# A change to a kernel

A Trainium2 kernel in Tile for eight cores. Each change is traced through the code before it is run; then its result is given, and at the end why.

## The inputs

From the reference program:

~~~python
D_MODEL = 1024
BATCH = 1
SEQ = 256
DEPTH = 2
GRID_W = 64
CTX_LEN = 256
N_MIXERS = 3
N_MOD = 6
EPS = 1e-6
S5_GROUP = 16
S5_GROUPS = D_MODEL // S5_GROUP
S5_STATE = 64
N_DIRS = 2
DT_MIN = 1e-3
DT_MAX = 1e-1
POOL_WINDOWS = (2, 4, 8, 16)
POOL_GROUPS = len(POOL_WINDOWS)
POOL_WIDTH = D_MODEL // POOL_GROUPS
FNET_GROUPS = 4
FNET_WIDTH = D_MODEL // FNET_GROUPS
D_FF = 2816
N_EXPERTS = 8
TOP_K = 2
D_FF_EXPERT = 3584
N_S5_LAYERS = (DEPTH - 1) // N_MIXERS + 1
N_POOL_LAYERS = (DEPTH - 2) // N_MIXERS + 1
N_FNET_LAYERS = (DEPTH - 3) // N_MIXERS + 1
N_DENSE_LAYERS = (DEPTH + 1) // 2
N_MOE_LAYERS = DEPTH // 2
kernel_name = "hybrid_s5_pool_fourier_moe_dit"
~~~

The reference program's inputs, by name, type and shape, before any split over the cores:

~~~text
x: bfloat16 [1, 256, 1024]
c: bfloat16 [1, 1024]
ctx: bfloat16 [1, 256, 1024]
c_ctx: bfloat16 [1024]
ada_w: bfloat16 [2, 1024, 6144]
ada_b: bfloat16 [2, 6144]
norm_mix: bfloat16 [2, 1024]
norm_ffn: bfloat16 [2, 1024]
norm_final: bfloat16 [1024]
s5_lambda_re: bfloat16 [1, 2, 64, 64]
s5_lambda_im: bfloat16 [1, 2, 64, 64]
s5_log_step: bfloat16 [1, 2, 64]
s5_b_re: bfloat16 [1, 2, 64, 64, 16]
s5_b_im: bfloat16 [1, 2, 64, 64, 16]
s5_c_re: bfloat16 [1, 2, 64, 16, 64]
s5_c_im: bfloat16 [1, 2, 64, 16, 64]
s5_d: bfloat16 [1, 1024]
s5_glu_w: bfloat16 [1, 1024, 1024]
s5_glu_b: bfloat16 [1, 1024]
pool_w: bfloat16 [1, 4, 256, 256]
pool_b: bfloat16 [1, 1024]
pool_scale: bfloat16 [1, 1024]
fnet_w: bfloat16 [0, 1024, 1024]
fnet_b: bfloat16 [0, 1024]
ffn_w_gate: bfloat16 [1, 1024, 2816]
ffn_w_up: bfloat16 [1, 1024, 2816]
ffn_w_down: bfloat16 [1, 2816, 1024]
moe_router: bfloat16 [1, 1024, 8]
moe_w_gate: bfloat16 [1, 8, 1024, 3584]
moe_w_up: bfloat16 [1, 8, 1024, 3584]
moe_w_down: bfloat16 [1, 8, 3584, 1024]
~~~

## The kernel

This version passes the check below. Parts that the changes do not touch are left out, as marked.

~~~python
import contextlib
import numpy as np
import ml_dtypes
import concourse.bass as bass
from concourse import mybir
DBG = None
BF = mybir.dt.bfloat16
F32 = mybir.dt.float32
ALU = mybir.AluOpType
ACTF = mybir.ActivationFunctionType
S3 = ("core_a", "core_b", "hbm")
EPS = 1e-6
def input_shard_spec():
    g = (None, None, S3)
    return {
        "s5_lambda_re": g + (None,),
        "s5_lambda_im": g + (None,),
        "s5_log_step": g,
        "s5_b_re": g + (None, None),
        "s5_b_im": g + (None, None),
        "s5_c_re": g + (None, None),
        "s5_c_im": g + (None, None),
        "s5_d": (None, S3),
        "s5_glu_w": (None, None, S3),
        "s5_glu_b": (None, S3),
        "ffn_w_gate": (None, None, S3),
        "ffn_w_up": (None, None, S3),
        "ffn_w_down": (None, S3, None),
        "moe_w_gate": (None, S3, None, None),
        "moe_w_up": (None, S3, None, None),
        "moe_w_down": (None, S3, None, None),
    }
def _consts():
    kk = np.tile(np.concatenate([7.0 - np.arange(8), [1.0, 8.0, 0.5], 8.0 * np.arange(64)]), (128, 1))
    kk[64:, 0:8] = np.arange(8)
    f32 = np.ascontiguousarray(kk.astype(np.float32))
    iota = np.tile(np.arange(256), (128, 1))
    ident = np.eye(128)
    sel = np.zeros((128, 2, 64))
    for blk in range(2):
        for c in range(32):
            for sh in range(2):
                sel[blk * 64 + c * 2 + sh, sh, blk * 32 + c] = 1
    pools = []
    for win in (2, 4, 8, 16):
        m = np.zeros((64, 64))
        for t in range(64):
            lo, hi = max(t - win // 2, 0), min(t + win // 2, 64)
            m[t, lo:hi] = 1.0 / (hi - lo)
            m[t, t] -= 1.0
        b = np.zeros((128, 128))
        b[:64, :64] = m.T
        b[64:, 64:] = m.T
        pools.append(b)
    tri = np.triu(np.ones((128, 128)), 1)
    ones = np.ones((128, 128))
    raw = np.zeros((128, 152), dtype=ml_dtypes.bfloat16)
    raw[:, 0:150] = f32.view(ml_dtypes.bfloat16)
    bf = np.concatenate([ident, sel.reshape(128, 128)] + pools + [tri, ones, iota], axis=1).astype(ml_dtypes.bfloat16)
    bf = np.concatenate([raw, bf], axis=1)
    shift = np.zeros((128, 480))
    for k in range(128):
        shift[k, k + 112] = 1
        shift[k, 352 + 112 + k % 16] = 1
    return np.ascontiguousarray(bf), shift.astype(ml_dtypes.bfloat16)
def kernel(tc, ins, outs):
    nc = tc.nc
    V, A, PL, T, SP = nc.vector, nc.scalar, nc.gpsimd, nc.tensor, nc.sync
    out = outs[0]
    dep = mybir.DependencyInfo(mybir.DependencyClass.Sync, mybir.DependencyReason.DATA)
    def after(i, m):
        tc.add_manual_dep(i.ins, m.ins.name, dep, reason="pace")
        return i
    def dump(name, ap):
        if DBG is None:
            return
        t = nc.dram_tensor("dbg_" + name, list(ap.shape), ap.dtype, kind="Internal")
        DBG[name] = "dbg_" + name
        SP.dma_start(out=t[:] if len(ap.shape) == 1 else t[:], in_=ap)
    pid_sp = SP.partition_id()
    pid_v = V.partition_id()
    pid_p = PL.partition_id()
    cb_np, cs_np = _consts()
    cb_d = nc.inline_tensor(cb_np, name="cst_bf16")
    m4_d = nc.inline_tensor(np.ascontiguousarray(np.tile(np.eye(32), (4, 4)).astype(np.float32)), name="cst_m4")
# ... lines 86 to 93 left out
    ):
        def psa(shape=(128, 512), dt=F32):
            return PSA.tile(list(shape), dt, name="pa", tag="pa")
        def psb(shape=(128, 1024), dt=F32):
            return PSB.tile(list(shape), dt, name="pb", tag="pb")
        cur = {"A": 57344, "B": 114688, "G": 43008, "W": 28672}
        def ralloc(reg, shape, dt, name):
            n = int(np.prod(shape[1:])) * (4 if dt == F32 else 2)
            t = R.tile(list(shape), dt, name=name, tag=name, offset=cur[reg])
            cur[reg] += (n + 31) // 32 * 32
            lim = {"A": 114688, "B": 172032, "G": 57344, "W": 43008}[reg]
            assert cur[reg] <= lim, (name, cur[reg])
            return t
        def ct(shape, dt, name, off):
            return C.tile(list(shape), dt, name=name, tag=name, offset=off)
        def pt(shape, dt, name):
            return P.tile(list(shape), dt, name=name, tag=name)
        RB0 = RBP.tile([128, 2048], BF, name="RB0")
        RB1 = RBP.tile([128, 2048], BF, name="RB1")
        adag = RBP.tile([128, 8, 18], F32, name="adag")
# ... lines 114 to 116 left out
        iota = cb[:, 1024:1280]
        ident = cb[:, 0:128]
        sel = cb[:, 128:256].rearrange("p (s c) -> p s c", s=2)
        poolm = cb[:, 256:768].rearrange("p (w c) -> p w c", w=4)
        tri = cb[:, 768:896]
        ones = cb[:, 896:1024]
        es = contextlib.ExitStack()
        cc = es.enter_context(tc.collective(replica_groups=[list(range(8))], shared_outs=[RB0[:], RB1[:], adag[:]], sems=11))
        def ag(dst, src, i, pat, rearr=False):
            kw = {"rearrange": pat} if rearr else {"repeat": pat}
            inc = cc.remote_dma_broadcast_einops(dst, src, remote_sem=cc.sems[i], **kw)
            return cc.wait_inc(cc.sems[i], inc, acquire=[dst])
        ccol = pt([128, 2, 8], BF, "ccol")
        lam = ralloc("G", [8, 2, 128], BF, "lam")
# ... lines 131 to 141 left out
        SP.dma_start(out=lst[:], in_=ins["s5_log_step"][0].rearrange("d g -> g d"))
        SP.dma_start(out=lam[:, 0, :].rearrange("g (d p) -> g d p", d=2), in_=ins["s5_lambda_re"][0].rearrange("d g p -> g d p"))
        SP.dma_start(out=lam[:, 1, :].rearrange("g (d p) -> g d p", d=2), in_=ins["s5_lambda_im"][0].rearrange("d g p -> g d p"))
        A.dma_start(out=cball[:, 0:280], in_=cb_d[:, 0:280])
        A.activation(dum2[:], mhalf[:], ACTF.Exp)
        SP.dma_start(out=ccol[:, 0, :], in_=ins["c_ctx"][:].rearrange("(p k) -> p k", k=8))
        SP.dma_start(out=ccol[:, 1, :], in_=ins["c"][0].rearrange("(p k) -> p k", k=8))
        X = ralloc("B", [128, 4, 1024], BF, "X")
# ... lines 150 to 152 left out
        SP.dma_start(out=X[64:128], in_=ins["x"][0].rearrange("(p s) n -> p s n", s=4))
# ... lines 154 to 156 left out
        awv = [ins["ada_w"][l].rearrange("(p k) n -> p k n", k=8) for l in range(2)]
        SP.dma_start(out=wm[:, :, 0, :], in_=awv[0][:, :, bass.ds(pid_sp * 128, 128)])
        rowt = pt([1, 3, 128], BF, "rowt")
        SP.dma_start(out=rowt[:, 0, :], in_=ins["ada_b"][0:1, bass.ds(pid_sp * 128, 128)])
        SP.dma_start(out=rowt[:, 1, :], in_=ins["ada_b"][0:1, bass.ds(pid_sp * 128 + 1024, 128)])
        SP.dma_start(out=rowt[:, 2, :], in_=ins["norm_mix"][0:1, bass.ds(pid_sp * 128, 128)])
        SP.dma_start(out=wm[:, :, 1, :], in_=awv[0][:, :, bass.ds(pid_sp * 128 + 1024, 128)])
        SP.dma_start(out=cb[:, 128:1024], in_=cb_d[:, 280:1176])
        csh = ralloc("B", [128, 480], BF, "csh")
        SP.dma_start(out=dcolb[:], in_=ins["s5_d"][0].rearrange("(p o) -> p o", o=1))
        AN = (4, 5)
# ... lines 168 to 170 left out
        def lawb(l, h):
            SP.dma_start(out=awb[l][:, 4 * h : 4 * h + 4], in_=awv[l][:, 4 * h : 4 * h + 4, bass.ds(pid_sp * (128 * AN[l]) + (6144 - 1024 * AN[l]), 128 * AN[l])])
        def lvb(l):
            SP.dma_start(out=vr[41 + 4 * l : 45 + 5 * l], in_=ins["ada_b"][l, bass.ds(pid_sp * (128 * AN[l]) + (6144 - 1024 * AN[l]), 128 * AN[l])].rearrange("(t p) -> t p", p=128))
        lawb(0, 0)
        lvb(0)
        lvb(1)
        SP.dma_start(out=vr[0:8], in_=ins["norm_mix"][1].rearrange("(k p) -> k p", p=128))
        lawb(0, 1)
        SP.dma_start(out=vr[8:24], in_=ins["norm_ffn"][:].rearrange("l (k p) -> (l k) p", p=128))
        SP.dma_start(out=vr[24:32], in_=ins["pool_b"][0].rearrange("(k p) -> k p", p=128))
        SP.dma_start(out=vr[32:40], in_=ins["pool_scale"][0].rearrange("(k p) -> k p", p=128))
        SP.dma_start(out=vr[40:41], in_=ins["s5_glu_b"][:])
        lawb(1, 0)
        lawb(1, 1)
        gluw = ct([128, 8, 128], BF, "gluw", 5632)
        SP.dma_start(out=gluw[:], in_=ins["s5_glu_w"][0].rearrange("(k p) n -> p k n", p=128))
        wfg = ralloc("B", [128, 8, 352], BF, "wfg")
        wfu = ralloc("B", [128, 8, 352], BF, "wfu")
        wfd = ralloc("B", [128, 3, 1024], BF, "wfd")
        SP.dma_start(out=wfg[:], in_=ins["ffn_w_gate"][0].rearrange("(k p) n -> p k n", p=128))
        SP.dma_start(out=wfu[:], in_=ins["ffn_w_up"][0].rearrange("(k p) n -> p k n", p=128))
        poolw = pt([128, 8, 256], BF, "poolw")
        SP.dma_start(out=wfd[:, 0:2], in_=ins["ffn_w_down"][0, 0:256].rearrange("(k p) n -> p k n", p=128))
        SP.dma_start(out=wfd[0:96, 2], in_=ins["ffn_w_down"][0, 256:352])
        r9f = pt([128, 8, 8], BF, "r9f")
        gsrc = ins["moe_w_gate"][0, 0].rearrange("(k p) n -> p k n", p=128)
        usrc = ins["moe_w_up"][0, 0].rearrange("(k p) n -> p k n", p=128)
        dsrc = ins["moe_w_down"][0, 0].rearrange("(f p) n -> p f n", p=128)
        wg, wu, wd = [None] * 4, [None] * 4, [None] * 4
        def load_gu(i, up, qs, m=None):
            wl, src, base, nm = (wu, usrc, 57344, "wu%d") if up else (wg, gsrc, 0, "wg%d")
            if wl[i] is None:
                wl[i] = R.tile([128, 8, 896], BF, name=nm % i, tag=nm % i, offset=base + 14336 * i)
            t = wl[i]
            for a_, b_ in qs:
                d_ = SP.dma_start(out=t[:, a_:b_], in_=src[:, a_:b_, 896 * i : 896 * i + 896])
                if m is not None:
                    after(d_, m)
        FULL = ((0, 4), (4, 8))
        def load_d(p):
            t = R.tile([128, 28, 256], BF, name="wd%d" % p, tag="wd%d" % p, offset=114688 + 14336 * p)
            for a_, b_ in ((0, 14), (14, 28)) if p < 3 else ((0, 14), (14, 21), (21, 28)):
                SP.dma_start(out=t[:, a_:b_], in_=dsrc[:, a_:b_, 256 * p : 256 * p + 256])
            wd[p] = t
        def rsq(dst, src, n, shape, E_=PL):
            E_.tensor_scalar(dst, src, 1.0 / n, EPS, ALU.mult, ALU.add)
            PL.tensor_tensor(dst, dst, mhalf[:].to_broadcast(shape), ALU.pow)
        def warm(n, al=psa):
            wt_ = al()
            for _ in range(n):
                T.matmul(wt_[:, 0:512], ident, cb[:, 0:512], start=True, stop=True)
        ms = contextlib.ExitStack()
        ms.enter_context(tc.manual_schedule(engines={mybir.EngineType.PE, mybir.EngineType.Activation, mybir.EngineType.DVE, mybir.EngineType.SP, mybir.EngineType.Pool}))
        zi_ = ralloc("G", [128, 384], BF, "zi_")
        osel = pt([128, 2, 32], BF, "osel")
        PL.memset(zi_[:], 0.0)
        PL.dma_start(out=X[0:64], in_=ins["ctx"][0].rearrange("(p s) n -> p s n", s=4))
        PL.tensor_copy(zi_[:, 128:256], ident)
        PL.tensor_copy(osel[:, 0], zi_[:, bass.ds(pid_p * 32 + 128, 32)])
        PL.tensor_copy(osel[:, 1], zi_[:, bass.ds(pid_p * 32, 32)])
        lstb = ralloc("G", [8, 128], BF, "lstb")
        V.tensor_copy(lstb[:].rearrange("g (d p) -> g d p", d=2), lst[:].unsqueeze(2).to_broadcast([8, 2, 64]))
        pl_ = psa((128, 24), BF)
        for i, s in enumerate((lam[:, 0, :], lam[:, 1, :], lstb[:])):
# ... lines 236 to 241 left out
        def small():
            _n[0] += 1
            return sm[:, _n[0] - 1, :]
        step = small()
        A.activation(step, lt[:, 16:24], ACTF.Exp)
        a_, yb = small(), small()
        V.tensor_tensor(a_, lre, step, ALU.mult)
        V.scalar_tensor_tensor(yb, lim, 1.0 / (2 * np.pi), step, ALU.mult, ALU.mult)
        E = ralloc("G", [128, 8, 10], F32, "E")
        V.tensor_tensor(E[:], a_.unsqueeze(2).to_broadcast([128, 8, 10]), kk[:, 0:10].unsqueeze(1).to_broadcast([128, 8, 10]), ALU.mult)
        A.activation(E[:], E[:], ACTF.Exp)
        th = small()
        A.activation(th, a_, ACTF.Tanh, scale=0.5)
        sct = pt([128, 2, 8], F32, "sct")
        A.activation(sct[:], ccol[:], ACTF.Tanh, scale=0.5)
        MG = 12582912.0
        TPI = 6.283185
# ... lines 259 to 262 left out
        def phase(E_, ph_, pr_, k0, k1):
            n = k1 - k0
            E_.tensor_tensor(ph_[:, 0], yb.unsqueeze(2).to_broadcast([128, 8, n]), kk[:, k0:k1].unsqueeze(1).to_broadcast([128, 8, n]), ALU.mult)
            E_.tensor_scalar(ph_[:, 1], ph_[:, 0], 0.25, None, ALU.add)
            E_.tensor_scalar(pr_[:], ph_[:], MG, -MG, ALU.add, ALU.add)
            E_.tensor_tensor(ph_[:], ph_[:], pr_[:], ALU.subtract)
# ... lines 269 to 271 left out
        with nc.allow_low_precision("sums of at most one nonzero term"):
            V.tensor_reduce(csh[:, 464:480], ident.rearrange("p (a b) -> p b a", b=16), mybir.AxisListType.X, ALU.add)
        sc2 = pt([128, 2, 8], F32, "sc2")
        V.scalar_tensor_tensor(sc2[:], sct[:], 1.0, ccol[:], ALU.add, ALU.mult)
# ... lines 276 to 281 left out
        V.scalar_tensor_tensor(em1, th, 2.0, t0, ALU.mult, ALU.mult)
        nr, t1, t2, t3, t4, l2, kr, ki = [small() for _ in range(8)]
        V.tensor_tensor(l2, lre, lre, ALU.mult)
        V.tensor_tensor(t3, lim, lim, ALU.mult)
# ... lines 286 to 289 left out
        PW = ralloc("G", [128, 2, 8, 9], F32, "PW")
# ... lines 291 to 323 left out
        def bx(t):
            return t.unsqueeze(2).to_broadcast([128, 8, 8, 16])
# ... lines 326 to 375 left out
        CY = ralloc("B", [128, 2, 8, 8, 16], BF, "CY")
# ... lines 377 to 379 left out
        def cy(E_, n1, n2, i):
            E_.tensor_tensor(n1[:], Px[:, 0, :, rev], bx(C1[:, i]), ALU.mult)
            E_.tensor_tensor(n2[:], Px[:, 1, :, rev], bx(C1[:, 1 - i]), ALU.mult)
            E_.tensor_tensor(CY[:, i], n1[:], n2[:], ALU.add if i == 0 else ALU.subtract)
# ... lines 384 to 396 left out
        U = ct([128, 8, 64], BF, "U", 4096)
# ... lines 398 to 405 left out
        def ada_t(pa_, l, t):
            for k in range(8):
                T.matmul(pa_[:, t : t + 1], awb[l][:, k, 128 * t : 128 * t + 128], scb[:, k : k + 1], start=(k == 0), stop=False)
            c_ = 41 + 4 * l + t
            T.matmul(pa_[:, t : t + 1], vr[:], ident[0:50, c_ : c_ + 1], start=False, stop=True)
        def ada_out(pa_, l):
            a_, b_ = (0, 4) if l == 0 else (4, 9)
            i_ = A.activation(adao[:, a_:b_], pa_[:, 0 : b_ - a_], ACTF.Copy)
            ag(adag[:, :, a_:b_], adao[:, a_:b_], 8 * l, "R p f -> S p R f")
            return i_
        K2 = ralloc("W", [128, 2, 128], BF, "K2")
        def k2(d):
            pk = psa((128, 128))
            sl = slice(64 * d, 64 * d + 64)
            for g in range(8):
                o = pk[:, 16 * g : 16 * g + 16]
                T.matmul(o, Bp[sl, 0, g].rearrange("p k h -> p (k h)"), Ct[sl, 0, g], start=(g == 0), stop=False)
                T.matmul(o, Bp[sl, 1, g].rearrange("p k h -> p (k h)"), Ct[sl, 2, g], start=False, stop=(d == 1 and g == 7))
            if d == 0:
                T.matmul(pk[:], csh[:, 352:480], dgd[:], start=False, stop=True)
            return pk
# ... lines 427 to 432 left out
        G = ralloc("A", [128, 2, 8, 64], BF, "G")
        H = [ralloc("W", [128, 8, 32], BF, "H%d" % i) for i in range(2)]
# ... lines 435 to 484 left out
        ada = pt([128, 2, 48], F32, "ada")
        FT = [(0, 128), (128, 128), (256, 96)]
        pYs = [psa((32, 4, 128)) for _ in range(2)]
        pbias = psa((128, 6))
        def bias_mm(i, wt):
            for f, (o, n) in enumerate(FT):
                for k in range(8):
                    T.matmul(pbias[0:n, 3 * i + f : 3 * i + f + 1], wt[:, k, o : o + n], shb[:, 0, k : k + 1], start=(k == 0), stop=(k == 7))
        def pyo(g):
            return pYs[g // 4][:, g % 4, :]
# ... lines 495 to 514 left out
        after(SP.dma_start(out=poolw[:], in_=ins["pool_w"][0].rearrange("g (k p) n -> p (g k) n", p=128)), zi)
        r8 = ralloc("W", [8, 128, 8], BF, "r8")
        after(SP.dma_start(out=r8[:], in_=ins["moe_router"][0].rearrange("(k p) e -> k p e", p=128)), zi)
        after(SP.dma_start(out=cb[:, 1024:1280], in_=cb_d[:, 1176:1432]), zi)
        load_gu(0, False, ((2, 5),), zi)
        wcols = pt([128, 3, 8], F32, "wcols")
# ... lines 521 to 529 left out
        def fold(E_, wt, k):
            if E_ is A:
                A.activation(wt[:, k], wt[:, k], ACTF.Copy, scale=wcols[:, 0, k : k + 1])
            else:
                V.tensor_scalar(wt[:, k], wt[:, k], wcols[:, 0, k : k + 1], None, ALU.mult)
# ... lines 535 to 581 left out
        INV = ct([128, 256], F32, "INV", 14848)
# ... lines 583 to 586 left out
        def gu(f, i, p2):
            o, n = FT[f]
            for k in range(8):
                T.matmul(p2[0:n, i, :], (wfg, wfu)[i][:, k, o : o + n], hall[:, k, :], start=(k == 0), stop=(k == 7))
# ... lines 591 to 593 left out
        for tt in range(2):
# ... lines 595 to 613 left out
        for tt in range(2):
# ... lines 615 to 624 left out
        gus = [C.tile([128, 2, 256], BF, name="gu_%d" % f, tag="gu_%d" % f, offset=(5632, 6656, 18944)[f]) for f in range(3)]
        def e1(f, p_):
            n = FT[f][1]
            V.tensor_tensor(gus[f][0:n], p_[0:n], INV[0:n].unsqueeze(1).to_broadcast([n, 2, 256]), ALU.mult)
            A.activation(gus[f][0:n, 0], gus[f][0:n, 0], ACTF.Silu, bias=bcol[0:n, f : f + 1])
        def e2(f):
            n = FT[f][1]
            V.scalar_tensor_tensor(act[0:n, f], gus[f][0:n, 1], bcol[0:n, 3 + f : 4 + f], gus[f][0:n, 0], ALU.add, ALU.mult)
# ... lines 633 to 643 left out
        def down(m, f):
            o, n = FT[f]
            d_ = pda[m][:] if m < 4 else pdb[m // 2 - 2][:, m % 2, 0:256]
            T.matmul(d_, wfd[0:n, f, m * 128 : m * 128 + 128], act[0:n, f], start=(f == 0), stop=(f == 2))
# ... lines 648 to 675 left out
        def pfold(k):
            g = k // 2
            V.scalar_tensor_tensor(poolw[:, k], poolw[:, k], wcols[:, 1, k : k + 1], pr2[:, 256 * g : 256 * g + 256], ALU.mult, ALU.mult)
# ... lines 679 to 681 left out
        for tt in range(2):
# ... lines 683 to 688 left out
        def pw_t(q):
            pb = psb((128, 8, 128), BF)
            for j in range(8):
                m = 8 * q + j
                g, oc, ic = m // 4, (m // 2) % 2, m % 2
                T.transpose(pb[:, j], poolw[:, 2 * g + ic, 128 * oc : 128 * oc + 128], ident)
            A.activation(pwT[:, 8 * q : 8 * q + 8], pb[:], ACTF.Copy)
        h2o = ct([128, 2, 128], BF, "h2o", 5632)
        h2i = V.tensor_copy(h2o[:], ph2[:])
        h2 = RB1[:].rearrange("p (t c) -> p t c", t=2)
        ag(RB1[:].rearrange("p (t r c) -> p t r c", t=2, r=8), h2o[:], 4, "R p t f -> S p t R f")
        xb = pt([128, 18], F32, "xb")
        jk = ct([128, 2, 128], BF, "jk", 6656)
        for tt in range(2):
            A.activation(jk[:, tt], ph2[:, tt], ACTF.Square, accum_out=xb[:, tt : tt + 1])
        pw_t(0)
        ph2T = psa((128, 256), BF)
        for tt in range(2):
            T.transpose(ph2T[:, 128 * tt : 128 * tt + 128], h2o[:, tt], ident)
        h2T = ct([128, 256], BF, "h2T", 6144)
        V.tensor_copy(h2T[:], ph2T[:])
        plp = psa((128, 16))
        for tt in range(2):
# ... lines 712 to 740 left out
        for tt in range(2):
            for hh in range(2):
                T.matmul(pmx[tt][hh][:], ones, dgp[:, 1, 4 * hh : 4 * hh + 4].rearrange("p k c -> p (k c)"), start=True, stop=False)
        for tt in range(2):
            for hh in range(2):
                T.matmul(pmx[tt][hh][:], ident, h2[:, tt, 512 * hh : 512 * hh + 512], start=False, stop=False)
        ssl = pt([128, 18], F32, "ssl")
        V.tensor_reduce(ssl[:], adag[:].rearrange("p r f -> p f r"), mybir.AxisListType.X, ALU.add)
        iv2 = pt([128, 2], F32, "iv2")
        A.activation(iv2[:], ssl[:, 0:2], ACTF.Sqrt, bias=epsc[:], scale=1.0 / 1024)
        V.reciprocal(iv2[:], iv2[:])
        pmw = ct([128, 2, 4, 128], BF, "pmw", 0)
        for tt in range(2):
            V.tensor_scalar(pmw[:, tt], poolm, iv2[:, tt : tt + 1], None, ALU.mult)
        plt_ = ct([128, 8, 256], BF, "plt", 4096)
        pps = [psb((128, 2, 2, 256)) for _ in range(2)]
        for q in range(4):
            pp = pps[q % 2][:, q // 2]
# ... lines 759 to 761 left out
        for q in range(4):
            pp = pps[q % 2][:, q // 2]
            if q % 2 == 0:
                A.activation(plt_[:, 2 * q : 2 * q + 2], pp, ACTF.Copy)
            else:
                V.tensor_copy(plt_[:, 2 * q : 2 * q + 2], pp)
        pwt = poolw[:, 0:2]
        h3o = poolw[:, 2]
        lgc = pt([128, 2, 8], F32, "lgc")
        h3 = ct([128, 2, 1024], BF, "h3", 15872)
        ss3 = pt([128, 2, 2], F32, "ss3")
        scr3 = ct([128, 1024], BF, "scr3", 0)
        scr5 = ct([128, 1024], BF, "scr5", 2048)
        for tt in range(2):
            for hh in range(2):
                pm_ = pmx[tt][hh]
                for gg in range(2):
# ... lines 779 to 781 left out
                    for kq in range(2):
                        T.matmul(o, plt_[:, 2 * g + kq, 128 * tt : 128 * tt + 128], poolw[:, 2 * g + kq, :], start=False, stop=(gg == 1 and kq == 1))
        px_ = psb((128, 1024))
        prb2 = px_[:, 0:16]
        for v in range(2):
            T.matmul(prb2, ones[0:1, :], rbh[:, v], start=(v == 0), stop=(v == 1))
        rb = pt([128, 16], F32, "rb")
        pl9 = px_[:, 16:32].rearrange("p (t e) -> p t e", t=2)
        for t_ in range(2):
            n = 0
# ... lines 792 to 796 left out
        def sqa(tt, hh):
            cs = (c0, c1)[hh]
            A.activation((scr3, scr5)[tt][:, cs], h3[:, tt, cs], ACTF.Square, accum_out=ss3[:, tt, hh : hh + 1])
        def sqv(tt, hh):
            cs = (c0, c1)[hh]
            V.scalar_tensor_tensor((scr3, scr5)[tt][:, cs], h3[:, tt, cs], 1.0, h3[:, tt, cs], ALU.mult, ALU.mult, accum_out=ss3[:, tt, hh : hh + 1])
        V.tensor_copy(h3[:, 0, c0], pmx[0][0][:])
        A.activation(h3[:, 0, c1], pmx[0][1][:], ACTF.Copy)
        V.tensor_copy(h3[:, 1, c0], pmx[1][0][:])
        sqa(0, 0)
        sqv(0, 1)
        A.activation(h3[:, 1, c1], pmx[1][1][:], ACTF.Copy)
        sqa(1, 0)
        sqv(1, 1)
        pres = px_[:, 512:768]
        for q in range(4):
            for tt in range(2):
                T.matmul(pres[32 * q : 32 * q + 32], osel[:, tt], h3[:, tt, 256 * q : 256 * q + 256], start=(tt == 0), stop=(tt == 1))
        iv3 = pt([128, 2], F32, "iv3")
        V.tensor_tensor(iv3[:], ss3[:, :, 0], ss3[:, :, 1], ALU.add)
        A.activation(iv3[:], iv3[:], ACTF.Sqrt, bias=epsc[:], scale=1.0 / 1024)
        V.tensor_copy(rb[:], prb2)
        V.tensor_tensor(lgc[:], ssl[:, 2:18].rearrange("p (t e) -> p t e", t=2), rb[:, 8:16].unsqueeze(1).to_broadcast([128, 2, 8]), ALU.add)
        V.tensor_tensor(lgc[:], pl9, lgc[:], ALU.add)
        A.activation(h3o[:], pres, ACTF.Copy)
        A.activation(dum2[:], gm0h[:], ACTF.Silu)
        V.reciprocal(iv3[:], iv3[:])
        lg = pt([128, 2, 9], F32, "lg")
        for tt in range(2):
            V.scalar_tensor_tensor(lg[:, tt, 0:8], lgc[:, tt], iv3[:, tt : tt + 1], rb[:, 0:8], ALU.mult, ALU.add)
        mx = pt([128, 2, 8], F32, "mx")
        rt = pt([128, 6, 2], F32, "rt")
        selb = pt([128, 2], BF, "selb")
        for tt in range(2):
            V.max(mx[:, tt], lg[:, tt, 0:8])
        le = lg[:, :, bass.ds(pid_v, 1)].rearrange("p t o -> p (t o)")
        V.tensor_tensor(selb[:], le, mx[:, :, 1], ALU.is_ge)
        V.tensor_tensor(rt[:, 3], selb[:], iv3[:], ALU.mult)
        ppos = px_[:, 32:36]
        pgq = [psb((128, 4, 256))]
        def zfill(n):
            for h in range(n):
                T.matmul(pgq[0][:, 2 * (h % 2) : 2 * (h % 2) + 2].rearrange("p j t -> p (j t)"), zz[:], cb[:, 0:512], start=True, stop=True)
        zfill(3)
        T.matmul(ppos[:, 0:1], tri, selb[:, 0:1], start=True, stop=True)
        T.matmul(ppos[:, 1:2], tri, selb[:, 1:2], start=True, stop=False)
        T.matmul(ppos[:, 1:2], ones, selb[:, 0:1], start=False, stop=True)
        T.matmul(ppos[:, 2:3], ones, selb[:, 0:1], start=True, stop=False)
        T.matmul(ppos[:, 2:3], ones, selb[:, 1:2], start=False, stop=True)
        zfill(4)
        Pi = ct([128, 2, 256], BF, "Pi", 6144)
        Pw = ct([128, 2, 256], BF, "Pw", 18944)
        ni_ = pt([128, 1], mybir.dt.int32, "ni_")
        nf_ = pt([128, 1], F32, "nf_")
        V.tensor_scalar(ni_[:], ppos[:, 2:3], 1.0, None, ALU.max)
        V.tensor_copy(rt[:, 4], ppos[:, 0:2])
        n2_ = pt([128, 1], mybir.dt.int32, "n2_")
        n2f = pt([128, 1], F32, "n2f")
        nw_ = pt([128, 1], mybir.dt.int32, "nw_")
        nwf = pt([128, 1], F32, "nwf")
        for tt in range(2):
            V.tensor_scalar(Pi[:, tt], iota, rt[:, 4, tt : tt + 1], rt[:, 3, tt : tt + 1], ALU.is_equal, ALU.mult)
        nreg = T.value_load(ni_[0:1, 0:1], min_val=1, max_val=256)
        sr1 = T.shape_register(0)
        T.move_shape([sr1], [[(1, nreg)]])
        sr2 = T.shape_register(1)
        sr3 = T.shape_register(2)
        def dmm2(o, l, r_, **kw):
            return T.matmul(o.shape_from_register(sr2), l, r_.shape_from_register(sr2), **kw)
        def dmm(o, l, r_, **kw):
            i_ = T.matmul(o.shape_from_register(sr1), l, r_.shape_from_register(sr1), **kw)
            return i_
        xs = ct([128, 8, 256], BF, "xs", 0)
        pgq.append(psb((128, 4, 256)))
        for c in range(2):
            for j in range(4):
                k = 4 * c + j
                for tt in range(2):
                    (dmm if c == 0 else T.matmul)(pgq[c][:, j], h3[:, tt, 128 * k : 128 * k + 128], Pi[:, tt], start=(tt == 0), stop=(tt == 1))
        for j in range(4):
            V.tensor_scalar(xs[:, j], pgq[0][:, j], wcols[:, 2, j : j + 1], ada[:, 1, 24 + j : 25 + j], ALU.mult, ALU.add)
            k = 4 + j
            A.activation(xs[:, k], pgq[1][:, j], ACTF.Identity, scale=wcols[:, 2, k : k + 1], bias=ada[:, 1, 24 + k : 25 + k])
        V.tensor_copy(nf_[:], ni_[:])
        V.tensor_scalar(n2f[:], nf_[:], 128.5, 255.0, ALU.is_gt, ALU.mult)
        V.tensor_scalar(n2f[:], n2f[:], 1.0, None, ALU.add)
        V.tensor_copy(n2_[:], n2f[:])
        V.tensor_scalar(nwf[:], nf_[:], 64.5, 511.0, ALU.is_lt, ALU.mult)
        V.tensor_scalar(nwf[:], nwf[:], 1.0, None, ALU.add)
        V.tensor_copy(nw_[:], nwf[:])
        V.tensor_tensor(rt[:, 1], mx[:, :, 0], mx[:, :, 1], ALU.add)
        V.scalar_tensor_tensor(rt[:, 1], rt[:, 1], -0.5, le, ALU.mult, ALU.add)
        A.activation(rt[:, 2], rt[:, 1], ACTF.Tanh)
        V.tensor_scalar(rt[:, 2], rt[:, 2], 0.5, 0.5, ALU.mult, ALU.add)
        V.tensor_tensor(rt[:, 2], rt[:, 2], selb[:], ALU.mult)
        for tt in range(2):
            V.tensor_scalar(Pw[:, tt], iota, rt[:, 4, tt : tt + 1], rt[:, 2, tt : tt + 1], ALU.is_equal, ALU.mult)
        for p in range(4):
            load_d(p)
        am = ct([128, 28, 256], BF, "am", 4096)
        pgs = [pmx[a_][b_][:].rearrange("p (j t) -> p j t", j=2) for a_ in range(2) for b_ in range(2)]
        order = [0, 4, 1, 5, 2, 6, 3, 7]
        for ki, k in enumerate(order):
            for b in range(2):
                for h, wl in enumerate((wg, wu)):
                    for j in range(2):
                        f = 2 * b + j
                        dmm(pgs[2 * b + h][:, j], wl[0][:, k, 128 * f : 128 * f + 128], xs[:, k], start=(ki == 0 and j == 0), stop=(ki == 7 and j == 1))
        for b in range(14):
            if b == 2:
                pgt, put = pgq[0][:, 0:2], pgq[0][:, 2:4]
            else:
                pgt, put = pgs[2 * (b % 2)], pgs[2 * (b % 2) + 1]
            if b > 1:
                for pp_, wl in ((pgt, wg), (put, wu)):
                    for j in range(2):
                        f = 2 * b + j
                        for k in range(8):
                            dmm(pp_[:, j], wl[f // 7][:, k, 128 * (f % 7) : 128 * (f % 7) + 128], xs[:, k], start=(k == 0), stop=(k == 7))
            A.activation(am[:, 2 * b : 2 * b + 2], pgt, ACTF.Silu)
            V.tensor_tensor(am[:, 2 * b : 2 * b + 2], am[:, 2 * b : 2 * b + 2], put, ALU.mult)
            if b == 3:
                ppw = psb((128, 2, 256), BF)
                for sl_ in range(2):
                    for tt in range(2):
                        T.transpose(ppw[:, sl_, 128 * tt : 128 * tt + 128], Pw[:, tt, 128 * sl_ : 128 * sl_ + 128], ident)
            if b == 13:
                nreg2 = T.value_load(n2_[0:1, 0:1], min_val=1, max_val=256)
                T.move_shape([sr2], [[(1, nreg2)]])
                nreg3 = T.value_load(nw_[0:1, 0:1], min_val=1, max_val=512)
                T.move_shape([sr3], [[(1, nreg3)]])
                A.activation(dum2[:], ident[:, 0:1], ACTF.Sqrt)
            if b == 3:
                V.tensor_copy(pwt[:], ppw[:])
        nf4 = R.tile([128, 256], BF, name="nf4", tag="nf4", offset=57344)
        for q in range(4):
            SP.dma_start(out=nf4[32 * q : 32 * q + 32], in_=ins["norm_final"][256 * q : 256 * q + 256].partition_broadcast(32))
        m4 = R.tile([128, 128], F32, name="m4", tag="m4", offset=57856)
        SP.dma_start(out=m4[:], in_=m4_d[:])
        mo = R.tile([128, 8, 2, 3, 32], BF, name="mo", tag="mo", offset=0)
        mob = R.tile([128, 8, 2, 32], BF, name="mob", tag="mob", offset=3072)
        yT = R.tile([128, 8, 256], BF, name="yT", tag="yT", offset=4096)
        yb_ = R.tile([128, 8, 2, 128], BF, name="yb", tag="yb", offset=8192)
        def fin_a(m):
            src, sc = pgs[m % 4][:, 0], ada[:, 1, 40 + m : 41 + m]
            if m in (0, 2, 4, 7):
                V.tensor_scalar(yT[:, m], src, sc, None, ALU.mult)
            else:
                A.activation(yT[:, m], src, ACTF.Copy, scale=sc)
            tp = psb((128, 2, 128), BF)
            for sl_ in range(2):
                T.transpose(tp[:, sl_], yT[:, m, 128 * sl_ : 128 * sl_ + 128], ident)
            if m in (0, 2, 4, 6):
                A.activation(yb_[:, m], tp[:], ACTF.Copy)
            else:
                V.tensor_copy(yb_[:, m], tp[:])
        def fin_b(m):
            po = psb((128, 256))
            T.matmul(po[:], yb_[:, m, 0], pwt[:, 0], start=True, stop=False)
            dmm2(po[:], yb_[:, m, 1], pwt[:, 1], start=False, stop=True)
            ov = mo[:, :, m % 2, m // 2, :] if m < 6 else mob[:, :, m % 2, :]
            iv_ = po[:].rearrange("p (s f) -> p s f", s=8)
            if m in (0, 2, 4, 7):
                V.tensor_copy(ov, iv_)
            else:
                A.activation(ov, iv_, ACTF.Copy)
        def pace():
            wt_ = psb()
            T.matmul(wt_[:, 0:512].shape_from_register(sr3), ident, cb[:, 0:512].shape_from_register(sr3), start=True, stop=True)
        def dn(m, f):
            q, j = m // 2, m % 2
            dmm(pgs[m % 4][:, 0], wd[q][:, f, 128 * j : 128 * j + 128], am[:, f], start=(f == 0), stop=(f == 27))
        for m in range(6):
            for f in range(28):
                dn(m, f)
                if m > 0 and f == 15:
                    fin_a(m - 1)
                if m > 0 and f == 27:
                    fin_b(m - 1)
            pace()
        for f in range(14):
            dn(6, f)
        fin_a(5)
        for f in range(14):
            dn(7, f)
# ... lines 982 to 984 left out
        ag(RB0[:, 0:1536].rearrange("p (r f) -> p r f", r=8), mo[:].rearrange("p s h q f -> p s (h q f)"), 5, "R p S f -> S p R f", rearr=True)
        pace()
        for f0 in (14, 21):
            for m in (6, 7):
                for f in range(f0, f0 + 7):
                    dn(m, f)
                if f0 == 21 and m == 7:
                    fin_a(6)
        fin_a(7)
        fin_b(6)
        fin_b(7)
        rb5 = RB0[:, 1536:2048].rearrange("p (r f) -> p r f", r=8)
        inc5 = cc.remote_dma_broadcast_einops(rb5, mob[:].rearrange("p s h f -> p s (h f)"), remote_sem=cc.sems[9], rearrange="R p S f -> S p R f")
        ph4 = psa((128, 256))
        for h in range(2):
# ... lines 1000 to 1009 left out
        scr4 = R.tile([128, 256], BF, name="scr4", tag="scr4", offset=58368)
        h4o = R.tile([128, 256], BF, name="h4o", tag="h4o", offset=58880)
# ... lines 1012 to 1016 left out
        tn = R.tile([128, 256], F32, name="tn", tag="tn", offset=59392)
        V.tensor_tensor(tn[:], ph4[:], nf4[:], ALU.mult)
        A.activation(iv4[:], psf[:], ACTF.Sqrt, bias=epsc[:], scale=1.0 / 1024)
        V.reciprocal(iv4[:], iv4[:])
        V.tensor_scalar(h4o[:], tn[:], iv4[:], None, ALU.mult)
        fins = [RB1[64 * i : 64 * i + 64].rearrange("p (r c) -> p r c", r=8) for i in range(2)]
        inc6 = [cc.remote_dma_broadcast_einops(fins[i], h4o[64 * i : 64 * i + 64], remote_sem=cc.sems[(6, 10)[i]], repeat="R p f -> S p R f") for i in range(2)]
        for i in range(2):
            cc.wait_inc(cc.sems[(6, 10)[i]], inc6[i], acquire=[fins[i]])
            for j in range(2):
                q = 2 * i + j
                (SP if j == 0 else A).dma_start(out=out[0, :, 256 * q : 256 * q + 256].rearrange("(r t) c -> t r c", t=32), in_=fins[i][32 * j : 32 * j + 32])
        ms.close()
        es.close()
~~~

## The check

Each version is built for the chip and then run in the instruction-level simulator with its race detector on. The run must end, and the outputs must be finite and agree with the reference within bounds. A version can fail by a data race, a semaphore race, a deadlock, NaN or inf, wrong values, a read of memory that it has not written, or a refusal by the build. The simulator fills memory that was never written with NaN and refuses most reads of bytes that still belong to an earlier tile. Tile gives a tile its slot at its first write; tiles of one tag take their slots in the order in which the code first writes them, while other ready work may be reordered; a deadlock over slots is found when the kernel is built.

## Change 1, to the kernel above

~~~diff
--- before.py
+++ after.py
@@ -26,9 +26,9 @@
         "ffn_w_gate": (None, None, S3),
         "ffn_w_up": (None, None, S3),
         "ffn_w_down": (None, S3, None),
-        "moe_w_gate": (None, S3, None, None),
-        "moe_w_up": (None, S3, None, None),
-        "moe_w_down": (None, S3, None, None),
+        "moe_w_gate": (None, ("core_a", "core_b"), None, "hbm"),
+        "moe_w_up": (None, ("core_a", "core_b"), None, "hbm"),
+        "moe_w_down": (None, ("core_a", "core_b"), "hbm", None),
     }
 def _consts():
     kk = np.tile(np.concatenate([7.0 - np.arange(8), [1.0, 8.0, 0.5], 8.0 * np.arange(64)]), (128, 1))
@@ -194,9 +194,9 @@
         SP.dma_start(out=wfd[:, 0:2], in_=ins["ffn_w_down"][0, 0:256].rearrange("(k p) n -> p k n", p=128))
         SP.dma_start(out=wfd[0:96, 2], in_=ins["ffn_w_down"][0, 256:352])
         r9f = pt([128, 8, 8], BF, "r9f")
-        gsrc = ins["moe_w_gate"][0, 0].rearrange("(k p) n -> p k n", p=128)
-        usrc = ins["moe_w_up"][0, 0].rearrange("(k p) n -> p k n", p=128)
-        dsrc = ins["moe_w_down"][0, 0].rearrange("(f p) n -> p f n", p=128)
+        gsrc = [ins["moe_w_gate"][0, e].rearrange("(k p) n -> p k n", p=128) for e in range(2)]
+        usrc = [ins["moe_w_up"][0, e].rearrange("(k p) n -> p k n", p=128) for e in range(2)]
+        dsrc = [ins["moe_w_down"][0, e].rearrange("(f p) n -> p f n", p=128) for e in range(2)]
         wg, wu, wd = [None] * 4, [None] * 4, [None] * 4
         def load_gu(i, up, qs, m=None):
             wl, src, base, nm = (wu, usrc, 57344, "wu%d") if up else (wg, gsrc, 0, "wg%d")
@@ -204,14 +204,14 @@
                 wl[i] = R.tile([128, 8, 896], BF, name=nm % i, tag=nm % i, offset=base + 14336 * i)
             t = wl[i]
             for a_, b_ in qs:
-                d_ = SP.dma_start(out=t[:, a_:b_], in_=src[:, a_:b_, 896 * i : 896 * i + 896])
+                d_ = SP.dma_start(out=t[:, a_:b_], in_=src[i // 2][:, a_:b_, 896 * (i % 2) : 896 * (i % 2) + 896])
                 if m is not None:
                     after(d_, m)
         FULL = ((0, 4), (4, 8))
         def load_d(p):
             t = R.tile([128, 28, 256], BF, name="wd%d" % p, tag="wd%d" % p, offset=114688 + 14336 * p)
             for a_, b_ in ((0, 14), (14, 28)) if p < 3 else ((0, 14), (14, 21), (21, 28)):
-                SP.dma_start(out=t[:, a_:b_], in_=dsrc[:, a_:b_, 256 * p : 256 * p + 256])
+                SP.dma_start(out=t[:, a_:b_], in_=dsrc[a_ // 14][:, a_ % 14 : a_ % 14 + b_ - a_, 256 * p : 256 * p + 256])
             wd[p] = t
         def rsq(dst, src, n, shape, E_=PL):
             E_.tensor_scalar(dst, src, 1.0 / n, EPS, ALU.mult, ALU.add)
@@ -765,7 +765,7 @@
                 A.activation(plt_[:, 2 * q : 2 * q + 2], pp, ACTF.Copy)
             else:
                 V.tensor_copy(plt_[:, 2 * q : 2 * q + 2], pp)
-        pwt = poolw[:, 0:2]
+        pwt = poolw[:, 4:8]
         h3o = poolw[:, 2]
         lgc = pt([128, 2, 8], F32, "lgc")
         h3 = ct([128, 2, 1024], BF, "h3", 15872)
@@ -825,75 +825,84 @@
         for tt in range(2):
             V.scalar_tensor_tensor(lg[:, tt, 0:8], lgc[:, tt], iv3[:, tt : tt + 1], rb[:, 0:8], ALU.mult, ALU.add)
         mx = pt([128, 2, 8], F32, "mx")
-        rt = pt([128, 6, 2], F32, "rt")
-        selb = pt([128, 2], BF, "selb")
+        rt = pt([128, 6, 2, 2], F32, "rt")
+        selb = pt([128, 2, 2], BF, "selb")
         for tt in range(2):
             V.max(mx[:, tt], lg[:, tt, 0:8])
-        le = lg[:, :, bass.ds(pid_v, 1)].rearrange("p t o -> p (t o)")
-        V.tensor_tensor(selb[:], le, mx[:, :, 1], ALU.is_ge)
-        V.tensor_tensor(rt[:, 3], selb[:], iv3[:], ALU.mult)
-        ppos = px_[:, 32:36]
+        le = lg[:, :, bass.ds((pid_v // 2) * 2, 2)]
+        V.tensor_tensor(selb[:], le, mx[:, :, 1:2].to_broadcast([128, 2, 2]), ALU.is_ge)
+        V.tensor_tensor(rt[:, 3], selb[:], iv3[:].unsqueeze(2).to_broadcast([128, 2, 2]), ALU.mult)
+        ppos = px_[:, 32:38].rearrange("p (n e) -> p n e", e=2)
         pgq = [psb((128, 4, 256))]
         def zfill(n):
             for h in range(n):
                 T.matmul(pgq[0][:, 2 * (h % 2) : 2 * (h % 2) + 2].rearrange("p j t -> p (j t)"), zz[:], cb[:, 0:512], start=True, stop=True)
         zfill(3)
-        T.matmul(ppos[:, 0:1], tri, selb[:, 0:1], start=True, stop=True)
-        T.matmul(ppos[:, 1:2], tri, selb[:, 1:2], start=True, stop=False)
-        T.matmul(ppos[:, 1:2], ones, selb[:, 0:1], start=False, stop=True)
-        T.matmul(ppos[:, 2:3], ones, selb[:, 0:1], start=True, stop=False)
-        T.matmul(ppos[:, 2:3], ones, selb[:, 1:2], start=False, stop=True)
+        T.matmul(ppos[:, 0], tri, selb[:, 0], start=True, stop=True)
+        T.matmul(ppos[:, 1], tri, selb[:, 1], start=True, stop=False)
+        T.matmul(ppos[:, 1], ones, selb[:, 0], start=False, stop=True)
+        T.matmul(ppos[:, 2], ones, selb[:, 0], start=True, stop=False)
+        T.matmul(ppos[:, 2], ones, selb[:, 1], start=False, stop=True)
         zfill(4)
-        Pi = ct([128, 2, 256], BF, "Pi", 6144)
-        Pw = ct([128, 2, 256], BF, "Pw", 18944)
-        ni_ = pt([128, 1], mybir.dt.int32, "ni_")
-        nf_ = pt([128, 1], F32, "nf_")
-        V.tensor_scalar(ni_[:], ppos[:, 2:3], 1.0, None, ALU.max)
+        Pi = ct([128, 2, 2, 256], BF, "Pi", 6144)
+        Pw = ct([128, 2, 2, 256], BF, "Pw", 17920)
+        ni_ = pt([128, 2], mybir.dt.int32, "ni_")
+        nf_ = pt([128, 2], F32, "nf_")
+        V.tensor_scalar(ni_[:], ppos[:, 2], 1.0, None, ALU.max)
         V.tensor_copy(rt[:, 4], ppos[:, 0:2])
         n2_ = pt([128, 1], mybir.dt.int32, "n2_")
         n2f = pt([128, 1], F32, "n2f")
         nw_ = pt([128, 1], mybir.dt.int32, "nw_")
         nwf = pt([128, 1], F32, "nwf")
-        for tt in range(2):
-            V.tensor_scalar(Pi[:, tt], iota, rt[:, 4, tt : tt + 1], rt[:, 3, tt : tt + 1], ALU.is_equal, ALU.mult)
+        for e in range(2):
+            for tt in range(2):
+                V.tensor_scalar(Pi[:, e, tt], iota, rt[:, 4, tt, e : e + 1], rt[:, 3, tt, e : e + 1], ALU.is_equal, ALU.mult)
         nreg = T.value_load(ni_[0:1, 0:1], min_val=1, max_val=256)
-        sr1 = T.shape_register(0)
-        T.move_shape([sr1], [[(1, nreg)]])
+        sr1 = [T.shape_register(0), T.shape_register(3)]
+        T.move_shape([sr1[0]], [[(1, nreg)]])
         sr2 = T.shape_register(1)
         sr3 = T.shape_register(2)
         def dmm2(o, l, r_, **kw):
             return T.matmul(o.shape_from_register(sr2), l, r_.shape_from_register(sr2), **kw)
-        def dmm(o, l, r_, **kw):
-            i_ = T.matmul(o.shape_from_register(sr1), l, r_.shape_from_register(sr1), **kw)
+        def dmm(e, o, l, r_, **kw):
+            i_ = T.matmul(o.shape_from_register(sr1[e]), l, r_.shape_from_register(sr1[e]), **kw)
             return i_
-        xs = ct([128, 8, 256], BF, "xs", 0)
+        xs = [ct([128, 8, 256], BF, "xs", 0), RB1[:].rearrange("p (k t) -> p k t", k=8)]
         pgq.append(psb((128, 4, 256)))
-        for c in range(2):
+        def gather(e):
+            for c in range(2):
+                for j in range(4):
+                    k = 4 * c + j
+                    for tt in range(2):
+                        l_, r_ = h3[:, tt, 128 * k : 128 * k + 128], Pi[:, e, tt]
+                        if c == 0 or e == 1:
+                            dmm(e, pgq[c][:, j], l_, r_, start=(tt == 0), stop=(tt == 1))
+                        else:
+                            T.matmul(pgq[c][:, j], l_, r_, start=(tt == 0), stop=(tt == 1))
             for j in range(4):
-                k = 4 * c + j
-                for tt in range(2):
-                    (dmm if c == 0 else T.matmul)(pgq[c][:, j], h3[:, tt, 128 * k : 128 * k + 128], Pi[:, tt], start=(tt == 0), stop=(tt == 1))
-        for j in range(4):
-            V.tensor_scalar(xs[:, j], pgq[0][:, j], wcols[:, 2, j : j + 1], ada[:, 1, 24 + j : 25 + j], ALU.mult, ALU.add)
-            k = 4 + j
-            A.activation(xs[:, k], pgq[1][:, j], ACTF.Identity, scale=wcols[:, 2, k : k + 1], bias=ada[:, 1, 24 + k : 25 + k])
+                V.tensor_scalar(xs[e][:, j], pgq[0][:, j], wcols[:, 2, j : j + 1], ada[:, 1, 24 + j : 25 + j], ALU.mult, ALU.add)
+                k = 4 + j
+                A.activation(xs[e][:, k], pgq[1][:, j], ACTF.Identity, scale=wcols[:, 2, k : k + 1], bias=ada[:, 1, 24 + k : 25 + k])
+        gather(0)
+        nregb = T.value_load(ni_[0:1, 1:2], min_val=1, max_val=256)
+        T.move_shape([sr1[1]], [[(1, nregb)]])
         V.tensor_copy(nf_[:], ni_[:])
-        V.tensor_scalar(n2f[:], nf_[:], 128.5, 255.0, ALU.is_gt, ALU.mult)
+        V.tensor_tensor(n2f[:], nf_[:, 0:1], nf_[:, 1:2], ALU.max)
+        V.tensor_scalar(n2f[:], n2f[:], 128.5, 255.0, ALU.is_gt, ALU.mult)
         V.tensor_scalar(n2f[:], n2f[:], 1.0, None, ALU.add)
         V.tensor_copy(n2_[:], n2f[:])
-        V.tensor_scalar(nwf[:], nf_[:], 64.5, 511.0, ALU.is_lt, ALU.mult)
+        V.tensor_tensor(nwf[:], nf_[:, 0:1], nf_[:, 1:2], ALU.add)
+        V.tensor_scalar(nwf[:], nwf[:], 129.5, 511.0, ALU.is_lt, ALU.mult)
         V.tensor_scalar(nwf[:], nwf[:], 1.0, None, ALU.add)
         V.tensor_copy(nw_[:], nwf[:])
-        V.tensor_tensor(rt[:, 1], mx[:, :, 0], mx[:, :, 1], ALU.add)
-        V.scalar_tensor_tensor(rt[:, 1], rt[:, 1], -0.5, le, ALU.mult, ALU.add)
+        V.tensor_tensor(rt[:, 0, 0], mx[:, :, 0], mx[:, :, 1], ALU.add)
+        V.scalar_tensor_tensor(rt[:, 1], rt[:, 0, 0].unsqueeze(2).to_broadcast([128, 2, 2]), -0.5, le, ALU.mult, ALU.add)
         A.activation(rt[:, 2], rt[:, 1], ACTF.Tanh)
         V.tensor_scalar(rt[:, 2], rt[:, 2], 0.5, 0.5, ALU.mult, ALU.add)
         V.tensor_tensor(rt[:, 2], rt[:, 2], selb[:], ALU.mult)
-        for tt in range(2):
-            V.tensor_scalar(Pw[:, tt], iota, rt[:, 4, tt : tt + 1], rt[:, 2, tt : tt + 1], ALU.is_equal, ALU.mult)
         for p in range(4):
             load_d(p)
-        am = ct([128, 28, 256], BF, "am", 4096)
+        am = []
         pgs = [pmx[a_][b_][:].rearrange("p (j t) -> p j t", j=2) for a_ in range(2) for b_ in range(2)]
         order = [0, 4, 1, 5, 2, 6, 3, 7]
         for ki, k in enumerate(order):
@@ -901,32 +910,39 @@
                 for h, wl in enumerate((wg, wu)):
                     for j in range(2):
                         f = 2 * b + j
-                        dmm(pgs[2 * b + h][:, j], wl[0][:, k, 128 * f : 128 * f + 128], xs[:, k], start=(ki == 0 and j == 0), stop=(ki == 7 and j == 1))
+                        dmm(0, pgs[2 * b + h][:, j], wl[0][:, k, 128 * f : 128 * f + 128], xs[0][:, k], start=(ki == 0 and j == 0), stop=(ki == 7 and j == 1))
         for b in range(14):
             if b == 2:
-                pgt, put = pgq[0][:, 0:2], pgq[0][:, 2:4]
-            else:
-                pgt, put = pgs[2 * (b % 2)], pgs[2 * (b % 2) + 1]
+                gather(1)
+            pgt, put = pgs[2 * (b % 2)], pgs[2 * (b % 2) + 1]
             if b > 1:
                 for pp_, wl in ((pgt, wg), (put, wu)):
                     for j in range(2):
                         f = 2 * b + j
                         for k in range(8):
-                            dmm(pp_[:, j], wl[f // 7][:, k, 128 * (f % 7) : 128 * (f % 7) + 128], xs[:, k], start=(k == 0), stop=(k == 7))
-            A.activation(am[:, 2 * b : 2 * b + 2], pgt, ACTF.Silu)
-            V.tensor_tensor(am[:, 2 * b : 2 * b + 2], am[:, 2 * b : 2 * b + 2], put, ALU.mult)
+                            dmm(f // 14, pp_[:, j], wl[f // 7][:, k, 128 * (f % 7) : 128 * (f % 7) + 128], xs[f // 14][:, k], start=(k == 0), stop=(k == 7))
+            if b % 2 == 0:
+                am.append(ct([128, 4, 256], BF, "am%d" % (b // 2), 4096 + 1024 * b))
+            av = am[b // 2][:, 2 * (b % 2) : 2 * (b % 2) + 2]
+            A.activation(av, pgt, ACTF.Silu)
+            V.tensor_tensor(av, av, put, ALU.mult)
             if b == 3:
-                ppw = psb((128, 2, 256), BF)
-                for sl_ in range(2):
+                for e in range(2):
                     for tt in range(2):
-                        T.transpose(ppw[:, sl_, 128 * tt : 128 * tt + 128], Pw[:, tt, 128 * sl_ : 128 * sl_ + 128], ident)
+                        V.tensor_scalar(Pw[:, e, tt], iota, rt[:, 4, tt, e : e + 1], rt[:, 2, tt, e : e + 1], ALU.is_equal, ALU.mult)
+            if b == 4:
+                ppw = psb((128, 4, 256), BF)
+                for e in range(2):
+                    for sl_ in range(2):
+                        for tt in range(2):
+                            T.transpose(ppw[:, 2 * e + sl_, 128 * tt : 128 * tt + 128], Pw[:, e, tt, 128 * sl_ : 128 * sl_ + 128], ident)
             if b == 13:
                 nreg2 = T.value_load(n2_[0:1, 0:1], min_val=1, max_val=256)
                 T.move_shape([sr2], [[(1, nreg2)]])
                 nreg3 = T.value_load(nw_[0:1, 0:1], min_val=1, max_val=512)
                 T.move_shape([sr3], [[(1, nreg3)]])
                 A.activation(dum2[:], ident[:, 0:1], ACTF.Sqrt)
-            if b == 3:
+            if b == 4:
                 V.tensor_copy(pwt[:], ppw[:])
         nf4 = R.tile([128, 256], BF, name="nf4", tag="nf4", offset=57344)
         for q in range(4):
@@ -935,25 +951,31 @@
         SP.dma_start(out=m4[:], in_=m4_d[:])
         mo = R.tile([128, 8, 2, 3, 32], BF, name="mo", tag="mo", offset=0)
         mob = R.tile([128, 8, 2, 32], BF, name="mob", tag="mob", offset=3072)
-        yT = R.tile([128, 8, 256], BF, name="yT", tag="yT", offset=4096)
-        yb_ = R.tile([128, 8, 2, 128], BF, name="yb", tag="yb", offset=8192)
-        def fin_a(m):
-            src, sc = pgs[m % 4][:, 0], ada[:, 1, 40 + m : 41 + m]
+        yT = R.tile([128, 8, 2, 256], BF, name="yT", tag="yT", offset=4096)
+        yb_ = R.tile([128, 8, 4, 128], BF, name="yb", tag="yb", offset=14336)
+        def dtile(m, e):
+            if m < 6:
+                return pgs[m % 4][:, e]
+            return pgs[2][:, m - 6] if e == 0 else pgs[(3, 0)[m - 6]][:, 0]
+        def fin_a(m, e0=0, e1=2):
+            src = pgs[m % 4] if m < 6 else dtile(m, e0)
+            d_, sc = (yT[:, m] if m < 6 else yT[:, m, e0]), ada[:, 1, 40 + m : 41 + m]
             if m in (0, 2, 4, 7):
-                V.tensor_scalar(yT[:, m], src, sc, None, ALU.mult)
+                V.tensor_scalar(d_, src, sc, None, ALU.mult)
             else:
-                A.activation(yT[:, m], src, ACTF.Copy, scale=sc)
-            tp = psb((128, 2, 128), BF)
-            for sl_ in range(2):
-                T.transpose(tp[:, sl_], yT[:, m, 128 * sl_ : 128 * sl_ + 128], ident)
+                A.activation(d_, src, ACTF.Copy, scale=sc)
+            tp = psb((128, 2 * (e1 - e0), 128), BF)
+            for e in range(e0, e1):
+                for sl_ in range(2):
+                    T.transpose(tp[:, 2 * (e - e0) + sl_], yT[:, m, e, 128 * sl_ : 128 * sl_ + 128], ident)
             if m in (0, 2, 4, 6):
-                A.activation(yb_[:, m], tp[:], ACTF.Copy)
+                A.activation(yb_[:, m, 2 * e0 : 2 * e1], tp[:], ACTF.Copy)
             else:
-                V.tensor_copy(yb_[:, m], tp[:])
+                V.tensor_copy(yb_[:, m, 2 * e0 : 2 * e1], tp[:])
         def fin_b(m):
             po = psb((128, 256))
-            T.matmul(po[:], yb_[:, m, 0], pwt[:, 0], start=True, stop=False)
-            dmm2(po[:], yb_[:, m, 1], pwt[:, 1], start=False, stop=True)
+            for i in range(4):
+                (dmm2 if i % 2 else T.matmul)(po[:], yb_[:, m, i], pwt[:, i], start=(i == 0), stop=(i == 3))
             ov = mo[:, :, m % 2, m // 2, :] if m < 6 else mob[:, :, m % 2, :]
             iv_ = po[:].rearrange("p (s f) -> p s f", s=8)
             if m in (0, 2, 4, 7):
@@ -965,7 +987,8 @@
             T.matmul(wt_[:, 0:512].shape_from_register(sr3), ident, cb[:, 0:512].shape_from_register(sr3), start=True, stop=True)
         def dn(m, f):
             q, j = m // 2, m % 2
-            dmm(pgs[m % 4][:, 0], wd[q][:, f, 128 * j : 128 * j + 128], am[:, f], start=(f == 0), stop=(f == 27))
+            e = f // 14
+            dmm(e, dtile(m, e), wd[q][:, f, 128 * j : 128 * j + 128], am[f // 4][:, f % 4], start=(f % 14 == 0), stop=(f % 14 == 13))
         for m in range(6):
             for f in range(28):
                 dn(m, f)
@@ -988,9 +1011,11 @@
             for m in (6, 7):
                 for f in range(f0, f0 + 7):
                     dn(m, f)
+                if f0 == 14:
+                    fin_a(m, 0, 1)
                 if f0 == 21 and m == 7:
-                    fin_a(6)
-        fin_a(7)
+                    fin_a(6, 1, 2)
+        fin_a(7, 1, 2)
         fin_b(6)
         fin_b(7)
         rb5 = RB0[:, 1536:2048].rearrange("p (r f) -> p r f", r=8)
~~~

### Trace

1. Hunks in order.
 - Spec: the MoE weights now give a core two experts, each with half of the hidden width (1792).
 - `gsrc`, `usrc`, `dsrc` become two-entry lists; `load_gu` and `load_d` index them.
 - `pwt` moves from `poolw[:, 0:2]` to `poolw[:, 4:8]`.
 - Routing: `rt`, `selb`, `ppos`, `ni_`, `Pi`, `Pw` gain an expert axis. `Pi` is 6144..8192 and `Pw` 17920..19968 in C. `sr1` becomes two shape registers; `xs[1]` is a view of `RB1`.
 - `gather(e)`; `am` becomes seven tiles; `Pw` is written at b=3, `ppw` at b=4.
 - `yT`, `yb_` grow in R; `dtile`, `fin_a`, `fin_b`, `dn` and the tail are recast.

2. Weights. `S3` made one expert per pid before, and `le` used `bass.ds(pid_v, 1)`, so pid is the row-major index with hbm last. Experts (pid//2)*2 and the next match `lg[:, :, bass.ds((pid_v // 2) * 2, 2)]`, at most 6..8 of 9. `load_gu`: i=0 gives expert 0 columns 0:896, i=1 896:1792, i=3 expert 1 896:1792. `load_d`: (14,21) reads `dsrc[1][:, 0:7]`, and (21,28) reads 7:14. Hence f//14 is the expert throughout, and b=6 (f=12,13) and b=7 (f=14,15) never mix experts. The eight partial outputs are still summed over eight senders.

3. Routing shapes. `ppos` is px_ columns 32:38 as 3x2, past `pl9` at 16:32 and before `pres` at 512. `ppos[:, 0]` closes before `ppos[:, 1]` starts. By the Trainium skill's PSUM page a start flag clears bits over the bank and quadrants, not data, so the finished columns survive. `rt[:, 4]` takes `ppos[:, 0:2]` as [token half, expert], and `Pi` reads `rt[:, 4, tt, e : e + 1]`, a [128,1] operand. The weight is tanh(le - 0.5(m0+m1)) * 0.5 + 0.5, the two-way softmax. `rt[:, 0, 0]` is written before its broadcast read.

4. Does `Pi`, now 2048 bytes, hit live data? `plt` occupied 4096..8192, and its readers, the pmx and `pl9` matmuls, come earlier in the code. `am1` is 6144..8192, the same bytes, but is first written at b=2 after `gather(1)`, the last reader of `Pi`. Closed.

5. Does `Pw` hit `h3`? `h3` is 15872..19968 and `Pw` sits inside it. The last reader of `h3` is `gather(1)` at b=2; `Pw` is written at b=3. `am6` is 16384..18432 and overlaps `Pw`, whose readers are the b=4 transposes; `am6` is first written at b=12. `am5`, 14336..16384, is first written at b=10. All these follow in code order, so each release precedes the next owner.

6. May `xs[1]` use `RB1`? Size: 8*256 = 2048 bf16, exact. Local: `h2` is read by the identity matmuls into pmx before `gather(1)` writes, and Tile tracks that. All peers' h2 data was awaited on sem 4. Could a peer's final broadcast land in `RB1` while this core still reads `xs[1]` at b=13? A peer's `h4o` follows from `ph4`, built from the gathered MoE results of every sender. This core's `mob` follows `fin_b(7)`, which depends on `dn`, on `am`, and so on every matmul that reads `xs[1]`. The wait for `inc5` lies in left-out lines that the diff does not touch. The printed dependency orders it.

7. Stale columns. `gather(0)` has c=0 with register shape over `pgq[0]`, zeroed by `zfill`; c=1 is full width. `gather(1)` writes n1 columns of both; the rest hold finite values from `gather(0)` or the zeros of `zfill`. `pgs` are pmx banks, fully written, so columns above the counts stay finite. `Pw` is zero on rows above the count, so the product adds zero.

8. Shape registers. `sr1[0]` is set before `gather(0)`; `sr1[1]` is set on PE after it, and its first use is `gather(1)` at b=2. `n2f` takes the maximum of both counts, so the upper slot half is multiplied whenever either expert exceeds 128; with both at 128 or less the upper rows of `pwt` are zero and a one-column shape adds zero. `nwf` steers only `pace`.

9. Is there a cycle around `gather(1)`? PE: b=0,1 matmuls, gather matmuls, b=2 matmuls. V and A: b=0 and b=1 evacuation, gather evacuation, b=2 evacuation. PE at b=2 needs `pgs[0]`, `pgs[1]` freed by b=0, already ahead. For `psb`, the order is px_, pgq[0], pgq[1], ppw; px_ is last read for `ni_` and `rt[:, 4]` before `gather(0)`, and pgq[0] is last read in `gather(1)`, ahead of `ppw` at b=4. No cycle.

10. `ppw` is 4*256 bf16 = 2048 bytes, inside a pb slot. `pwt[:, 2e+sl]` matches `yb_[:, m, 2e+sl]`. The poolw slices 4:8 were last read by the pmx matmuls; `h3o` at slice 2 is untouched.

11. Down projection. For m=0..5, e=0 stops at f=13, then e=1 starts at f=14 in the other half of the bank; completed data stays. For m=6,7: e=0 goes to `pgs[2]` halves 0 and 1, run one after the other. m=6 e=1 goes to `pgs[3]`, last owned by m=3 and read by `fin_a(3)` during m=4. m=7 e=1 goes to `pgs[0]`, owned by m=4 and read by `fin_a(4)` during m=5. `pgs[2]` from m=2 is read during m=3.

12. Bank conflict? `fin_a(6, 0, 1)` reads `pgs[2]` on A and `fin_a(7, 0, 1)` reads its other half on V. The skill's PSUM page makes that a collision if simultaneous; both go through one pmx tile, and Tile serializes two engines in one bank of a tensor. PE meanwhile writes `pgs[3]` or `pgs[0]`.

13. Tail: `fin_a(6,0,1)` and `(7,0,1)` fill `yb_[:, m, 0:2]`, the later calls fill 2:4, and all precede `fin_b(6)` and `fin_b(7)`. R: `yT` is 4096..12288 inside wg0, `yb_` 14336..22528 inside wg1; those weights are last read at b=3 and b=6.

14. `fin_b`: starts at i=0 full width; i=1 and i=3 use `sr2` with matching operands; i=2 is full and accumulates on set bits. Correct.

15. Weighing: no fault stands on the printed lines. The riskiest access is the `xs[1]` write into the collectively shared `RB1`, closed by the chain through `fin_b(7)` and the `mob` send. What remains is builder behaviour, such as a fourth shape register. The forecast is a pass.

Verdict before the run: it passes the check (chance of passing: 80 in 100).

### Result

The version passed the check.

## Why change 1 passed

A near version deadlocked:

~~~text
concourse.bass_interp.DeadlockException: Deadlock detected!
Tile Pw_1260 (needed by I-1511, InstTensorScalarPtr from kernel.py::929) is waiting for a slot of tag 'Pw' (without tag= or offset=, a tile's tag is its name) of pool 'C' (bufs=1); live tiles on the bytes of that tag's free slots: am_1350.
If tiles on the same bytes must be live at the same time, give one of them other bytes, for example with offset= or a larger ring window.
Core 0, ins I-1512, InstTensorScalarPtr from kernel.py::929 deadlocked waiting for instruction I-1511, InstTensorScalarPtr from kernel.py::929 to start in instruction I-1512
[cut]
~~~

From that version to this one:

~~~diff
--- before.py
+++ after.py
@@ -903,5 +903,5 @@
         for p in range(4):
             load_d(p)
-        am = ct([128, 28, 256], BF, "am", 4096)
+        am = []
         pgs = [pmx[a_][b_][:].rearrange("p (j t) -> p j t", j=2) for a_ in range(2) for b_ in range(2)]
         order = [0, 4, 1, 5, 2, 6, 3, 7]
@@ -922,6 +922,9 @@
                         for k in range(8):
                             dmm(f // 14, pp_[:, j], wl[f // 7][:, k, 128 * (f % 7) : 128 * (f % 7) + 128], xs[f // 14][:, k], start=(k == 0), stop=(k == 7))
-            A.activation(am[:, 2 * b : 2 * b + 2], pgt, ACTF.Silu)
-            V.tensor_tensor(am[:, 2 * b : 2 * b + 2], am[:, 2 * b : 2 * b + 2], put, ALU.mult)
+            if b % 2 == 0:
+                am.append(ct([128, 4, 256], BF, "am%d" % (b // 2), 4096 + 1024 * b))
+            av = am[b // 2][:, 2 * (b % 2) : 2 * (b % 2) + 2]
+            A.activation(av, pgt, ACTF.Silu)
+            V.tensor_tensor(av, av, put, ALU.mult)
             if b == 3:
                 for e in range(2):
@@ -986,5 +989,5 @@
             q, j = m // 2, m % 2
             e = f // 14
-            dmm(e, dtile(m, e), wd[q][:, f, 128 * j : 128 * j + 128], am[:, f], start=(f % 14 == 0), stop=(f % 14 == 13))
+            dmm(e, dtile(m, e), wd[q][:, f, 128 * j : 128 * j + 128], am[f // 4][:, f % 4], start=(f % 14 == 0), stop=(f % 14 == 13))
         for m in range(6):
             for f in range(28):
~~~

The near version broke at `Pw`, at 17920, which holds 2*2*256 bf16 = 2048 bytes and so ends at 19968.

In the near version `am = ct([128, 28, 256], BF, "am", 4096)` is a single tile of 14336 bytes, 4096 to 18432. It shares 512 bytes (17920 to 18432) with `Pw`. It is first written at b=0 and read until the last `dn`, so it is still live when `Pw` is written at b=3. The message names this pair: `Pw_1260` waits, `am_1350` is live. Under the manual order, the `ppw` transposes and later `am` writes stand between that `Pw` write and the `dn` reads, so `am` cannot be released: a cycle.

The passing line is `am.append(ct([128, 4, 256], BF, "am%d" % (b // 2), 4096 + 1024 * b))`. Only `am6`, 16384 to 18432, overlaps `Pw`, and it is first written at b=12, after the b=4 transposes read `Pw`. `am1`, 6144 to 8192, takes the bytes of `Pi` at b=2 after `gather(1)`; `h3`, also last read there, yields to `Pw` at b=3.

The rule, a slot at first write and held until the last access, comes from the check and the message.

On a chip. No chip run of this version is shown, and a pass in the simulator leaves that open.

The trace in hindsight. The forecast was right. Step 5 decided it, with step 4 for `Pi`: each byte range passes on in code order because `am` is split.

Step 7 has one false phrase: "`Pw` is zero on rows above the count". `Pw` holds tokens on partitions and slots along the free axis, so what lies above the count, and is zero, is slot columns; they become rows only in `pwt`. Its conclusion stands.

Step 6 rested on left-out lines for the `inc5` wait, step 9 on the unprinted slot count of the pb pool, and step 2 inferred the pid order from the old spec and the old `le`. The pass settles, for the simulator, those doubts and the fourth shape register of step 15. Step 15 called `RB1` the riskiest access; the near run failed at `Pw` against `am` instead, a pair that step 5 had closed.

To carry over. One long-lived tile filled piece by piece occupies all its bytes from the first piece on.
